# A change to a kernel

A Trainium2 kernel in Tile for eight cores. Each change is traced through the code before it is run; then its result is given, and at the end why.

## The inputs

From the reference program:

~~~python
D_MODEL = 1024
BATCH = 1
SEQ = 512
DEPTH = 1
CHUNK = 64
D_SC = D_MODEL
SC_WIDTH = 3
D_CF = D_MODEL
CF_WIDTH = 31
D_POOL = D_MODEL
POOL_WINDOWS = (2, 4, 8, 16)
N_POOL_GROUPS = len(POOL_WINDOWS)
POOL_GROUP = D_POOL // N_POOL_GROUPS
N_BRANCHES = 3
SPLITS = np.cumsum([D_SC, D_SC, D_SC, D_CF, D_CF, D_POOL]).tolist()
IN_COLS = 3 * D_SC + 2 * D_CF + D_POOL + N_BRANCHES * D_MODEL
N_EXPERTS = 32
TOP_K = 4
D_FF = D_MODEL
SWIGLU_LIMIT = 7.0
SWIGLU_ALPHA = 1.702
EXPERT_BLOCK = 128
NORM_EPS = 1e-6
LN_EPS = 1e-5
N_MOD = 6
kernel_name = "hybrid_conv_pool_moe_streaming_block"
_drawn_inputs = setup_float32
def setup_float32(seed: int = 0) -> dict:
    key = jax.random.key(0)
    ks = jax.random.split(key, 32)
    f32 = jnp.float32
    d = D_MODEL
    def nrm(k, shape, scale):
        return jax.random.normal(k, shape, f32) * scale
    def gain(k, shape):
        return 1.0 + 0.05 * jax.random.normal(k, shape, f32)
    return {
        "x": nrm(ks[0], (BATCH, SEQ, d), 1.0),
        "c": nrm(ks[1], (BATCH, d), 1.0),
        "ada_w": nrm(ks[2], (DEPTH, d, N_MOD * d), 0.5 * d ** -0.5),
        "ada_b": nrm(ks[3], (DEPTH, N_MOD * d), 0.01),
        "mix_pre_g": gain(ks[4], (DEPTH, d)),
        "mix_post_g": gain(ks[5], (DEPTH, d)),
        "w_in": nrm(ks[6], (DEPTH, d, IN_COLS), d ** -0.5),
        "sc_conv": nrm(ks[7], (DEPTH, SC_WIDTH, D_SC), SC_WIDTH ** -0.5),
        "sc_out": nrm(ks[8], (DEPTH, D_SC, d), D_SC ** -0.5),
        "cf_conv": nrm(ks[9], (DEPTH, CF_WIDTH, D_CF), CF_WIDTH ** -0.5),
        "cf_conv_b": nrm(ks[10], (DEPTH, D_CF), 0.01),
        "cf_ln_g": gain(ks[11], (DEPTH, D_CF)),
        "cf_ln_b": nrm(ks[12], (DEPTH, D_CF), 0.01),
        "cf_out": nrm(ks[13], (DEPTH, D_CF, d), D_CF ** -0.5),
        "cf_out_b": nrm(ks[14], (DEPTH, d), 0.01),
        "pool_w": nrm(ks[15], (DEPTH, N_POOL_GROUPS, POOL_GROUP, POOL_GROUP), POOL_GROUP ** -0.5),
        "pool_scale": gain(ks[16], (DEPTH, d)),
        "w_o": nrm(ks[17], (DEPTH, d, d), d ** -0.5),
        "moe_pre_g": gain(ks[18], (DEPTH, d)),
        "moe_post_g": gain(ks[19], (DEPTH, d)),
        "w_router": nrm(ks[20], (DEPTH, d, N_EXPERTS), d ** -0.5),
        "b_router": nrm(ks[21], (DEPTH, N_EXPERTS), 0.01),
        "w_gu": nrm(ks[22], (DEPTH, N_EXPERTS, d, 2 * D_FF), d ** -0.5),
        "b_gu": nrm(ks[23], (DEPTH, N_EXPERTS, 2 * D_FF), 0.01),
        "w_down": nrm(ks[24], (DEPTH, N_EXPERTS, D_FF, d), D_FF ** -0.5),
        "b_down": nrm(ks[25], (DEPTH, N_EXPERTS, d), 0.01),
    }
def setup_float32(seed=0):
    import zlib
    import numpy as np
    out = dict(_drawn_inputs(seed))
    spreads = {}
    factors = {'cf_conv_b': 6.347,
     'cf_ln_g': 4.029,
     'cf_ln_b': 8.0,
     'cf_out_b': 8.0,
     'pool_scale': 2.89,
     'moe_post_g': 3.995,
     'b_router': 3.721,
     'b_gu': 8.0,
     'b_down': 8.0}
    for name, (base, spread) in spreads.items():
        noise = np.random.default_rng([zlib.crc32(name.encode()), seed]).standard_normal(out[name].shape)
        drawn = base * np.exp(spread * noise) if base else spread * noise
        out[name] = __import__('jax').numpy.asarray(drawn.astype(out[name].dtype))
    for name, factor in factors.items():
        out[name] = (out[name] * factor).astype(out[name].dtype)
    return out
def setup_inputs():
    return {k: jnp.asarray(v).astype(jnp.bfloat16) for k, v in setup_float32(0).items()}
~~~

## The kernel

This version passes the check below. Parts that the changes do not touch are left out, as marked.

~~~python
import numpy as np
import concourse.bass as bass
import concourse.tile as tile
from concourse import mybir
AX = ("core_a", "core_b", "hbm")
BF = mybir.dt.bfloat16
F16 = mybir.dt.float16
F32 = mybir.dt.float32
I32 = mybir.dt.int32
ALU = mybir.AluOpType
AF = mybir.ActivationFunctionType
# ... lines 12 to 18 stand in the diff
        "ada_w": (None, AX, None),
        "sc_conv": (None, None, AX),
        "cf_conv": (None, None, AX),
        "cf_conv_b": (None, AX),
        "w_gu": (None, AX, None, None),
        "b_gu": (None, AX, None),
        "w_down": (None, AX, None, None),
    }
def _core_table():
    t = np.zeros((8, 520), np.float32)
    pos = np.arange(1, 513)
    for r in range(8):
        w = (2, 4, 8, 16)[r // 2]
        t[r, :512] = 1.0 / np.minimum(pos, w)
# ... lines 33 to 48 left out
def kernel(tc, ins, outs):
    nc = tc.nc
    G, SP = nc.gpsimd, nc.sync
    V, S, PE = (_InOrder(tc, e) for e in (nc.vector, nc.scalar, nc.tensor))
    out = outs[0]
    ctab = nc.inline_tensor(_core_table(), name="ctab")
    from contextlib import ExitStack
    with ExitStack() as es:
        cp = es.enter_context(tc.sbuf_pool(name="const", bufs=1))
        wp = es.enter_context(tc.sbuf_pool(name="wts", bufs=1))
        pp = es.enter_context(tc.psum_pool(name="ps", bufs=1))
        def mmps(name, dt=F32, shape=(128, 512)):
            return pp.tile(list(shape), dt, name=name, tag="mm", bufs=5)
        def smps(name, dt=F32, shape=(128, 512)):
            return pp.tile(list(shape), dt, name=name, tag="sm", bufs=2)
        K = 1024
# ... lines 65 to 71 stand in the diff
            assert caps[reg][0] <= caps[reg][1], (reg, sz)
            return o
        warm_ps = []
        def warm(n):
            if not warm_ps:
                warm_ps.append(pp.tile([128, 512], F32, name="warm_ps", tag="warm", bufs=1))
                wsrc = cst("wsrc", [128, 512], BF)
                V.memset(wsrc[:], 0.0)
                warm_ps.append(wsrc)
            for _ in range(n):
                PE.matmul(warm_ps[0][:], lhsT=warm_ps[1][:, 0:128], rhs=warm_ps[1][:], start=True, stop=True)
        def rt(reg, name, shape, dt=F32):
            sz = int(np.prod(shape[1:])) * (2 if dt in (BF, F16) else 4)
            return wp.tile(list(shape), dt, name=name, offset=at(reg, sz))
        def cst(name, shape, dt=F32):
            return cp.tile(shape, dt, name=name)
        def tmp(name, shape=(128, 512), dt=F32, bufs=3):
            return cp.tile(list(shape), dt, name=name, tag="tmp%s%d" % (dt, int(np.prod(shape[1:]))), bufs=bufs)
        warm(10)
        pid_sp = SP.partition_id()
        pid_v = V.partition_id()
        prev = []
        def paced(dst, src, depth=3):
            i = SP.dma_start(out=dst, in_=src)
# ... lines 96 to 111 stand in the diff
        V.memset(eps6[:], 1e-6)
        dum = cst("dum", [128, 1])
        def preload(func, src):
# ... lines 115 to 124 stand in the diff
        paced(x_sb[:, 2:4, :], xv[:, 2:4, :])
        vA = cst("vA", [91, 128], BF)
        S.dma_start(out=vA[0:31, :], in_=ins["cf_conv"][0])
        S.dma_start(out=vA[31:34, :], in_=ins["sc_conv"][0])
        S.dma_start(out=vA[34:35, :], in_=ins["cf_conv_b"][:, :])
        S.dma_start(out=vA[35:43, :], in_=ins["mix_pre_g"][0, :].rearrange("(r c) -> r c", c=128))
        S.dma_start(out=vA[43:91, :], in_=ins["ada_b"][0, :].rearrange("(r c) -> r c", c=128))
# ... lines 132 to 135 left out
        tab = rt("PH", "tab", [128, 520])
        paced(tab[:], ctab[bass.ds(pid_sp, 1), :].to_broadcast([128, 520]))
        for h in range(2):
            paced(ada2[:, h * 2048:(h + 1) * 2048], ins["ada_w"][0, :, 2048 + h * 2048:4096 + h * 2048])
        xo = rt("PH", "xo", [64, 1024], BF)
        paced(xo[:], ins["x"][0, bass.ds(pid_sp * 64, 64), :])
        wr = cst("wr", [128, 8, 32], BF)
        br = cst("br", [1, 32], BF)
        bd = cst("bd", [32, 1024], BF)
        sco = wp.tile([128, 8, 1024], BF, name="sco", offset=DN1)
        pw = rt("PH", "pw", [128, 4, 2, 256], BF)
        cfo = wp.tile([128, 8, 1024], BF, name="cfo", offset=GU2)
        wo = wp.tile([128, 8, 1024], BF, name="wo", offset=GU2 + 16 * K)
# ... lines 149 to 155 stand in the diff
        wload(cfo, "cf_out")
        wload(wo, "w_o")
        paced(wr[:], ins["w_router"][0].rearrange("(k p) e -> p k e", p=128))
        paced(br[:], ins["b_router"][:, :])
# ... lines 160 to 170 stand in the diff
        identb = cst("identb", [128, 128], BF)
        identh = cst("identh", [128, 128], F16)
        onesm = cst("onesm", [128, 128], BF)
        ones1 = cst("ones1", [128, 128], BF)
        def rsqrt(o, ms, eps, shape, name):
            def cst(nm, shape, dt=F32):
# ... lines 177 to 186 stand in the diff
            ya = cst(name + "_ya", shape)
            for i in range(2):
                V.scalar_tensor_tensor(out=t1[:], in0=v_[:], scalar=-0.5, in1=cur, op0=ALU.mult, op1=ALU.mult)
                V.tensor_tensor(out=t2[:], in0=t1[:], in1=cur, op=ALU.mult)
                dst = ya[:] if i == 0 else o
                V.scalar_tensor_tensor(out=dst, in0=t2[:], scalar=1.5, in1=cur, op0=ALU.add, op1=ALU.mult)
                cur = dst
        modr1 = cst("modr1", [128, 8, 16])
        modr2 = cst("modr2", [128, 8, 32])
        rc_sa = rt("PH", "rc_sa", [128, 8, 64], F16)
        rc_p = rt("PH", "rc_p", [128, 8, 64], F16)
        rc_v = rt("PH", "rc_v", [128, 8, 64], F16)
        rc_g = [rt("PH", f"rc_g{i}", [128, 8, 64], F16) for i in range(3)]
        gall = cst("gall", [128, 4, 32], F16)
        ccs = {}
        def open_cc(outs_, name):
            cm = tc.collective(replica_groups=GROUPS, shared_outs=[o[:] for o in outs_], sems=len(outs_), stream=name)
            cc = cm.__enter__()
            ccs["cm"], ccs["cc"] = cm, cc
            ccs["sem"] = {id(o): r for o, r in zip(outs_, cc.sems)}
        def close_cc():
            ccs["cm"].__exit__(None, None, None)
        def exch(dst, src, mode, pattern, sizes=None):
            cc, recv = ccs["cc"], ccs["sem"][id(dst)]
            inc = cc.remote_dma_broadcast_einops(dst[:], src, remote_sem=recv, sizes=sizes, **{mode: pattern})
            cc.wait_inc(recv, inc, acquire=[dst[:]])
        open_cc([modr1, modr2, rc_v, rc_sa, rc_p, *rc_g, hall, gall], "mix")
        for t, n in ((onesm, 1.0 / 1024.0), (ones1, 1.0)):
            V.memset(t[:], n)
        sgc = cst("sgc", [128, 1])
        S.activation(out=sgc[:], in_=c_sb[:], func=AF.Sigmoid)
        preload(AF.Sqrt, sgc[:])
        ca = cst("ca", [128, 1], F16)
        V.tensor_tensor(out=ca[:], in0=c_sb[:], in1=sgc[:], op=ALU.mult)
        V.tensor_copy(out=identb[:], in_=identf)
        V.tensor_copy(out=identh[:], in_=identf)
        ssq = cst("ssq", [128, 4])
        srt = cst("srt", [128, 4])
        rst = cst("rst", [128, 4])
        def sq_act(b):
            S.activation(out=junk[:], in_=x_sb[:, b, :], func=AF.Square, scale=1.0 / 32.0, accum_out=ssq[:, b:b + 1])
        def sq_dve(b):
            V.scalar_tensor_tensor(out=xn[:, b, :], in0=x_sb[:, b, :], scalar=1.0 / 1024.0, in1=x_sb[:, b, :], op0=ALU.mult, op1=ALU.mult, accum_out=ssq[:, b:b + 1])
# ... lines 230 to 233 left out
        psv = smps("ps_vA", BF, (128, 128))
        PE.transpose(psv[:, 0:91], vA[:], identb[0:91, 0:91])
        V.tensor_copy(out=vtA[:], in_=psv[:, 0:91])
# ... lines 237 to 239 left out
        ps = smps("ps_mod1", shape=(128, 16))
        for j in range(16):
            PE.matmul(ps[:, j:j + 1], lhsT=ada[:, j * 128:(j + 1) * 128], rhs=ca[:], start=True, stop=True)
        V.tensor_copy(out=modp1[:], in_=ps[:])
        exch(modr1, modp1[:], "repeat", "R p f -> S p R f")
        sq_act(2)
# ... lines 246 to 252 stand in the diff
        for i, nm in enumerate(VB):
            G.dma_start(out=vB[i * 8:i * 8 + 8, :], in_=ins[nm][0, :].rearrange("(r c) -> r c", c=128))
        G.dma_start(out=vB[56:120, :], in_=ins["b_gu"][0].rearrange("e (r c) -> (e r) c", c=128))
        for b in range(4):
            if b < 3:
# ... lines 258 to 263 stand in the diff
        V.tensor_tensor(out=mod[:, 0:16], in0=mod[:, 0:16], in1=ada_b[:, 0:16], op=ALU.add)
        V.scalar_tensor_tensor(out=a1[:], in0=mod[:, 8:16], scalar=1.0, in1=vtA[:, 35:43], op0=ALU.add, op1=ALU.mult)
        for k in range(8):
            ps = mmps("ps_t", F16, (128, 512))
            for b in range(4):
                PE.transpose(ps[:, b * 128:(b + 1) * 128], xn[:, b, k * 128:(k + 1) * 128], identh[:])
            if k % 2 == 0:
                V.tensor_scalar(out=hT[:, k, :], in0=ps[:], scalar1=a1[:, k:k + 1], scalar2=mod[:, k:k + 1], op0=ALU.mult, op1=ALU.add)
            else:
                S.activation(out=hT[:, k, :], in_=ps[:], func=AF.Identity, scale=a1[:, k:k + 1], bias=mod[:, k:k + 1])
        def section(s):
            ps = mmps(f"ps_s{s}")
            for k in range(8):
                PE.matmul(ps[:], lhsT=w_in[:, k, s, :], rhs=hT[:, k, :], start=(k == 0), stop=(k == 7))
            return ps
        vpad = rt("GU1", "vpad", [128, 542], F16)
# ... lines 280 to 290 stand in the diff
        sg = tmp("sg")
        S.activation(out=sg[:], in_=ps_g[:], func=AF.Sigmoid)
        V.tensor_tensor(out=vpad[:, 30:542], in0=ps_a[:], in1=sg[:], op=ALU.mult)
        for j in range(34):
            V.tensor_scalar(out=dg[:, j, :], in0=identb[:], scalar1=vtA[:, j:j + 1], scalar2=None, op0=ALU.mult)
        ps_u = section(5)
        S.copy(out=up_[:, 16:528], in_=ps_u[:])
        ps_c = section(1)
        c_s = tmp("c_s")
        S.copy(out=c_s[:], in_=ps_c[:])
        ps_x = section(2)
        V.tensor_tensor(out=cxp[:, 2:514], in0=ps_x[:], in1=c_s[:], op=ALU.mult)
        ps_cv = mmps("ps_cv")
        for j in range(31):
            PE.matmul(ps_cv[:], lhsT=dg[:, j, :], rhs=vpad[:, j:j + 512], start=(j == 0), stop=(j == 30))
        V.tensor_tensor(out=s2[:, 16:528], in0=up_[:, 16:528], in1=up_[:, 15:527], op=ALU.add)
        V.scalar_tensor_tensor(out=s4[:, 16:528], in0=s2[:, 14:526], scalar=tab[:, 512:513], in1=s2[:, 16:528], op0=ALU.mult, op1=ALU.add)
        V.scalar_tensor_tensor(out=s2[:, 16:528], in0=s4[:, 12:524], scalar=tab[:, 513:514], in1=s4[:, 16:528], op0=ALU.mult, op1=ALU.add)
        V.scalar_tensor_tensor(out=s4[:, 16:528], in0=s2[:, 8:520], scalar=tab[:, 514:515], in1=s2[:, 16:528], op0=ALU.mult, op1=ALU.add)
        V.tensor_tensor(out=s2[:, 16:528], in0=s4[:, 16:528], in1=tab[:, 0:512], op=ALU.mult)
        p_s = rt("GU1", "p_s", [128, 512], F16)
        V.tensor_tensor(out=p_s[:], in0=s2[:, 16:528], in1=up_[:, 16:528], op=ALU.subtract)
        exch(rc_p, p_s[:], "rearrange", "R p (S t) -> S p R t")
        vc = rt("GU1", "vc", [128, 512], F16)
        S.activation(out=vc[:], in_=ps_cv[:], func=AF.Identity, bias=vtA[:, 34:35])
        exch(rc_v, vc[:], "rearrange", "R p (S t) -> S p R t")
        ps_b = section(0)
        b_s = tmp("b_s")
        S.copy(out=b_s[:], in_=ps_b[:])
        ps_c3 = mmps("ps_c3")
        for j in range(3):
            PE.matmul(ps_c3[:], lhsT=dg[:, 31 + j, :], rhs=cxp[:, j:j + 512], start=(j == 0), stop=(j == 2))
        sa = rt("GU1", "sa", [128, 512], F16)
        V.tensor_tensor(out=sa[:], in0=ps_c3[:], in1=b_s[:], op=ALU.mult)
        exch(rc_sa, sa[:], "rearrange", "R p (S t) -> S p R t")
        vtB = cst("vtB", [128, 120])
        ps = smps("ps_vB", BF, (128, 128))
        PE.transpose(ps[:, 0:120], vB[:], identb[0:120, 0:120])
        V.tensor_copy(out=vtB[:], in_=ps[:, 0:120])
        bgu = vtB[:, 56:120].rearrange("p (e f) -> p e f", e=4)
        def vec(nm):
            i = VB.index(nm)
            return vtB[:, i * 8:i * 8 + 8]
        def bc(v8, t=64):
            return v8.unsqueeze(2).to_broadcast([128, 8, t])
        def bt(v, t=64):
            return v.unsqueeze(1).to_broadcast([128, 8, t])
        def r3(t):
            return t[:].rearrange("p (k t) -> p k t", k=8)
        gt_s = [rt("PH", f"gt{i}", [128, 512], F16) for i in range(3)]
        def gate(i):
            ps = section(6 + i)
# ... lines 343 to 348 stand in the diff
        for k in range(8):
# ... lines 350 to 356 stand in the diff
        V.tensor_tensor(out=mu2[:], in0=mu[:, 0:64], in1=mu[:, 0:64], op=ALU.mult)
        var = cst("var", [128, 64])
        V.tensor_tensor(out=var[:], in0=mu[:, 64:128], in1=mu2[:], op=ALU.subtract)
        rln = cst("rln", [128, 64])
        rsqrt(rln[:], var[:], 1e-5, [128, 64], "rl")
        z1 = tmp("z1")
# ... lines 363 to 377 stand in the diff
        S.copy(out=modp2[:], in_=ps[:])
        exch(modr2, modp2[:], "repeat", "R p f -> S p R f")
        def proj(w, rhs, name, brow=None):
            ps = mmps(name)
            for m in range(8):
                for k in range(8):
                    PE.matmul(ps[:, m * 64:(m + 1) * 64], lhsT=w[:, k, m * 128:(m + 1) * 128], rhs=rhs[:, k, :], start=(k == 0), stop=(k == 7 and brow is None))
                if brow is not None:
                    PE.matmul(ps[:, m * 64:(m + 1) * 64], lhsT=brow[:, m * 128:(m + 1) * 128], rhs=ones1[0:1, 0:64], start=False, stop=True)
            return ps
        ps_yc = mmps("ps_yc")
        for m in range(8):
            for kk in range(2):
                PE.matmul(ps_yc[:, m * 64:(m + 1) * 64], lhsT=pw[:, m // 2, kk, (m % 2) * 128:(m % 2) * 128 + 128], rhs=rc_p[:, (m // 2) * 2 + kk, :], start=(kk == 0), stop=(kk == 1))
        ps_ya = proj(sco, rc_sa, "ps_ya")
        yc = tmp("yc")
        V.tensor_tensor(out=r3(yc), in0=r3(ps_yc), in1=bc(vec("pool_scale")), op=ALU.mult)
        xT = cst("xT", [128, 512])
        ps = smps("ps_xT", BF, (128, 512))
        for k in range(8):
            PE.transpose(ps[:, k * 64:(k + 1) * 64], xo[:, k * 128:(k + 1) * 128], identb[0:64, 0:64])
        S.copy(out=xT[:], in_=ps[:])
        V.tensor_reduce(out=mod[:, 16:48], in_=modr2[:].rearrange("p r f -> p f r"), axis=XY.X, op=ALU.add)
        V.tensor_tensor(out=mod[:, 16:48], in0=mod[:, 16:48], in1=ada_b[:, 16:48], op=ALU.add)
        gA = cst("gA", [128, 8])
        V.tensor_tensor(out=gA[:], in0=mod[:, 16:24], in1=vec("mix_post_g"), op=ALU.mult)
        a2 = cst("a2", [128, 8])
        V.scalar_tensor_tensor(out=a2[:], in0=mod[:, 32:40], scalar=1.0, in1=vec("moe_pre_g"), op0=ALU.add, op1=ALU.mult)
        sh2 = mod[:, 24:32]
        gB = cst("gB", [128, 8])
        V.tensor_tensor(out=gB[:], in0=mod[:, 40:48], in1=vec("moe_post_g"), op=ALU.mult)
        base = rt("PH", "base", [128, 512])
        V.tensor_tensor(out=r3(base), in0=r3(yc), in1=rc_g[2][:], op=ALU.mult)
        t2 = tmp("t2")
        V.tensor_tensor(out=r3(t2), in0=r3(ps_ya), in1=rc_g[0][:], op=ALU.mult)
        V.tensor_tensor(out=base[:], in0=base[:], in1=t2[:], op=ALU.add)
        ps_yb = proj(cfo, vn, "ps_yb", cob)
        t3 = tmp("t3")
        V.tensor_tensor(out=r3(t3), in0=r3(ps_yb), in1=rc_g[1][:], op=ALU.mult)
        mT = rt("PH", "mT", [128, 8, 64], F16)
        V.tensor_tensor(out=mT[:].rearrange("p k t -> p (k t)"), in0=t3[:], in1=base[:], op=ALU.add)
        warm(4)
        ps_y = proj(wo, mT, "ps_y")
        def rms_sq(src, name, t=64, between=None):
            sq = cp.tile([128, 8, t], F16, name=name + "_sq", tag="rsq%d" % t, bufs=2 if t < 64 else 1)
# ... lines 423 to 437 left out
        V.tensor_tensor(out=r3(t5), in0=r3(yg), in1=bt(ry[:]), op=ALU.mult)
        x1T = cst("x1T", [128, 512])
        V.tensor_tensor(out=x1T[:], in0=t5[:], in1=xT[:], op=ALU.add)
# ... lines 441 to 443 left out
        V.tensor_tensor(out=r3(t6), in0=r3(xa), in1=bt(rx1[:]), op=ALU.mult)
        h2f = tmp("h2f")
        V.tensor_tensor(out=r3(h2f), in0=r3(t6), in1=bc(sh2), op=ALU.add)
        preload(AF.Exp, rx1[:, 0:1])
        h2T = cst("h2T", [128, 8, 64], F16)
        S.copy(out=h2T[:].rearrange("p k t -> p (k t)"), in_=h2f[:])
        h2lo = cst("h2lo", [128, 8, 64], F16)
        V.tensor_tensor(out=h2lo[:].rearrange("p k t -> p (k t)"), in0=h2f[:], in1=h2T[:].rearrange("p k t -> p (k t)"), op=ALU.subtract)
        ps_h = mmps("ps_h", F16, (64, 1024))
        for k in range(8):
            PE.transpose(ps_h[:, k * 128:(k + 1) * 128], h2T[:, k, :], identh[:])
        ps_l = smps("ps_l", shape=(64, 32))
        for i, t in enumerate((h2T, h2lo)):
            for k in range(8):
                PE.matmul(ps_l[:], lhsT=t[:, k, :], rhs=wr[:, k, :], start=(i == 0 and k == 0), stop=False)
        PE.matmul(ps_l[:], lhsT=ones1[0:1, 0:64], rhs=br[:], start=False, stop=True)
        lg = cst("lg", [64, 32])
        V.tensor_copy(out=lg[:], in_=ps_l[:])
        top8 = cst("top8", [64, 8])
        V.max(out=top8[:], in_=lg[:])
        nmx = cst("nmx", [64, 1])
        V.tensor_scalar(out=nmx[:], in0=top8[:, 0:1], scalar1=-1.0, scalar2=None, op0=ALU.mult)
        ex = cst("ex", [64, 32])
        S.activation(out=ex[:], in_=lg[:], func=AF.Exp, bias=nmx[:])
        em = cst("em", [64, 32])
        V.scalar_tensor_tensor(out=em[:], in0=lg[:], scalar=top8[:, 3:4], in1=ex[:], op0=ALU.is_ge, op1=ALU.mult)
        es_ = cst("es_", [64, 1])
        V.tensor_reduce(out=es_[:], in_=em[:], axis=XY.X, op=ALU.add)
        ri = cst("ri", [64, 1])
        V.reciprocal(out=ri[:], in_=es_[:])
        gts = cst("gts", [64, 32], F16)
        V.tensor_scalar(out=gts[:], in0=em[:], scalar1=ri[:], scalar2=None, op0=ALU.mult)
        exch(gall, gts[:], "repeat", "R (b t) e -> S (R t) b e", sizes={"b": 4, "t": 16})
        h2r = cp.tile([64, 1024], F16, name="h2r", tag="rows", bufs=1)
        S.copy(out=h2r[:, 0:512], in_=ps_h[:, 0:512])
        V.tensor_copy(out=h2r[:, 512:1024], in_=ps_h[:, 512:1024])
        S.activation(out=dum[0:64, :], in_=ex[:, 0:1], func=AF.Sigmoid)
        exch(hall, h2r[:], "repeat", "R (b t) d -> S (R t) b d", sizes={"b": 4, "t": 16})
        ps_gT = smps("ps_gT", F16, (32, 64))
        PE.transpose(ps_gT[:], gts[:], identh[0:64, 0:64])
        gT = cst("gT", [32, 64], F16)
        S.copy(out=gT[:], in_=ps_gT[:])
        load_gu(0)
        load_dn(0)
        load_gu(1)
        load_dn(1)
        load_gu(2)
# ... lines 491 to 641 stand in the diff
        srf = [cst(f"srf{i}", [128, 32]) for i in HF]
        rf = [cst(f"rf{i}", [128, 32]) for i in HF]
# ... lines 644 to 650 stand in the diff
                PE.matmul(ps_f[i][:, k * 32:(k + 1) * 32], lhsT=bd[:, k * 128:(k + 1) * 128], rhs=gT[:, i * 32:(i + 1) * 32], start=True, stop=False)
                for b in range(2):
                    PE.matmul(ps_f[i][:, k * 32 + b * 16:k * 32 + b * 16 + 16], lhsT=yr[i][:, b, k * 128:(k + 1) * 128], rhs=tmask[:], start=False, stop=(b == 1))
            S.activation(out=sqf[i][:].rearrange("p k t -> p (k t)"), in_=ps_f[i][:], func=AF.Square)
            V.tensor_tensor(out=r3(yg2[i]), in0=r3(ps_f[i]), in1=bc(gB[:], 32), op=ALU.mult)
            for k in range(8):
                PE.matmul(ps_n[i][:], lhsT=onesm[:], rhs=sqf[i][:, k, :], start=(k == 0), stop=(k == 7))
            S.activation(out=srf[i][:], in_=ps_n[i][:], func=AF.Sqrt, bias=eps6[:])
        def f2(i):
            V.reciprocal(out=rf[i][:], in_=srf[i][:])
            V.tensor_tensor(out=r3(t7[i]), in0=r3(yg2[i]), in1=bt(rf[i][:], 32), op=ALU.mult)
            V.tensor_tensor(out=ob[i][:], in0=r3(t7[i]), in1=r3(x1T)[:, :, i * 32:(i + 1) * 32], op=ALU.add)
        def f3(i):
# ... lines 664 to 671 stand in the diff
        f3(0)
        f2(1)
        f3(1)
        close_cc()
        ov = out[0].rearrange("(r h p) d -> h p r d", h=2, p=32)
        for i in range(2):
            SP.dma_start(out=ov[i], in_=oall[i][:])
~~~

## The check

Each version is built for the chip and then run in the instruction-level simulator with its race detector on. The run must end, and the outputs must be finite and agree with the reference within bounds. A version can fail by a data race, a semaphore race, a deadlock, NaN or inf, wrong values, a read of memory that it has not written, or a refusal by the build. The simulator fills memory that was never written with NaN and refuses most reads of bytes that still belong to an earlier tile. Tile gives a tile its slot at its first write; tiles of one tag take their slots in the order in which the code first writes them, while other ready work may be reordered; a deadlock over slots is found when the kernel is built.

## Change 1, to the kernel above

~~~diff
--- before.py
+++ after.py
@@ -12,7 +12,8 @@
 XY = mybir.AxisListType
 GROUPS = [list(range(8))]
 C = 128
-CM = 96
+LEV = (64, 128, 192)
+WL = LEV[-1]
 def input_shard_spec():
     return {
         "c": (None, AX),
@@ -65,7 +66,7 @@
         GU0, GU1, GU2, DN0, DN1, PH = 0, 32 * K, 64 * K, 96 * K, 112 * K, 128 * K
         gu_off = [GU0, GU1, GU2, GU0]
         dn_off = [DN0, DN1, DN0, DN1]
-        caps = {"GU0": [GU0, GU0 + 32 * K], "GU1": [GU1, GU1 + 32 * K], "DN0": [DN0, DN0 + 16 * K], "PH": [PH, PH + 40 * K]}
+        caps = {"GU0": [GU0, GU0 + 32 * K], "GU1": [GU1, GU1 + 32 * K], "DN0": [DN0, DN0 + 16 * K], "PH": [PH, PH + 41 * K]}
         def at(reg, sz):
             o = caps[reg][0]
             caps[reg][0] += (sz + 31) // 32 * 32
@@ -96,16 +97,16 @@
             if len(prev) >= depth:
                 tc.add_manual_dep(i.ins, prev[-depth].ins.name, mybir.DependencyInfo(mybir.DependencyClass.Sync, mybir.DependencyReason.DATA), reason="pace")
             prev.append(i)
-        iotah = cst("iotah", [128, C], F16)
+        iotah = cst("iotah", [128, WL], F16)
         acc = rt("PH", "acc", [128, 4, 1024], F16)
         G.memset(acc[:], 0.0)
         hall = rt("PH", "hall", [128, 4, 1024], F16)
         x_sb = rt("GU0", "x_sb", [128, 4, 1024], BF)
         xn = rt("GU0", "xn", [128, 4, 1024], F16)
-        ada = rt("GU0", "ada", [128, 2048], BF)
-        ada2 = rt("GU0", "ada2", [128, 4096], BF)
-        junk = rt("GU0", "junk", [128, 1024], F16)
-        dg = rt("DN0", "dg", [128, 34, 128], BF)
+        dg = rt("GU0", "dg", [128, 34, 128], BF)
+        ada = rt("DN0", "ada", [128, 2048], BF)
+        ada2 = rt("DN0", "ada2", [128, 4096], BF)
+        junk = rt("DN0", "junk", [128, 1024], F16)
         w_in = rt("GU1", "w_in", [128, 8, 9, 128], BF)
         hT = rt("GU1", "hT", [128, 8, 512], F16)
         eps6 = cst("eps6", [128, 1])
@@ -115,10 +116,10 @@
             S.activation(out=dum[0:src.shape[0], :], in_=src, func=func, scale=0.0, bias=eps6[0:src.shape[0], :])
         c_sb = cst("c_sb", [128, 1], BF)
         S.dma_start(out=c_sb[:], in_=ins["c"][:, :].rearrange("a p -> p a"))
-        kt = nc.inline_tensor(np.concatenate([np.eye(128), np.triu(np.ones((128, 128)), 1), np.broadcast_to(np.arange(C), (128, C))], 1).astype(np.float32), name="kt")
-        ktab = cst("ktab", [128, 384])
+        kt = nc.inline_tensor(np.concatenate([np.eye(128), np.triu(np.ones((128, 128)), 1), np.broadcast_to(np.arange(WL), (128, WL))], 1).astype(np.float32), name="kt")
+        ktab = cst("ktab", [128, 256 + WL])
         S.dma_start(out=ktab[:], in_=kt[:, :])
-        identf, utf, iota = ktab[:, 0:128], ktab[:, 128:256], ktab[:, 256:384]
+        identf, utf, iota = ktab[:, 0:128], ktab[:, 128:256], ktab[:, 256:256 + WL]
         xv = ins["x"][0].rearrange("(b p) d -> p b d", p=128)
         paced(x_sb[:, 0:2, :], xv[:, 0:2, :])
         paced(ada[:], ins["ada_w"][0, :, 0:2048])
@@ -149,7 +150,7 @@
         def wload(t, nm):
             for k in range(0, 8, 2):
                 paced(t[:, k:k + 2, :], ins[nm][0, k * 128:(k + 2) * 128, :].rearrange("(k p) n -> p k n", p=128))
-        cob = rt("GU0", "cob", [1, 1024], BF)
+        cob = rt("DN0", "cob", [1, 1024], BF)
         paced(cob[:], ins["cf_out_b"][:, :])
         wload(sco, "sc_out")
         paced(pw[:], ins["pool_w"][0].rearrange("g (k p) n -> p g k n", p=128))
@@ -160,11 +161,11 @@
         paced(bd[:], ins["b_down"][0])
         gu_t, dn_t = {}, {}
         def load_gu(e):
-            t = gu_t[e] = wp.tile([128, 8, 2048], BF, name=f"gu{e}", offset=gu_off[e])
+            t = gu_t[e] = gu_t[0] if e == 3 else wp.tile([128, 8, 2048], BF, name=f"gu{e}", offset=gu_off[e])
             for k in range(8):
                 paced(t[:, k, :], ins["w_gu"][0, e, k * 128:(k + 1) * 128, :])
         def load_dn(e):
-            t = dn_t[e] = wp.tile([128, 8, 1024], BF, name=f"dn{e}", offset=dn_off[e])
+            t = dn_t[e] = dn_t[e - 2] if e > 1 else wp.tile([128, 8, 1024], BF, name=f"dn{e}", offset=dn_off[e])
             for k in range(0, 8, 2):
                 paced(t[:, k:k + 2, :], ins["w_down"][0, e, k * 128:(k + 2) * 128, :].rearrange("(k p) n -> p k n", p=128))
         preload(AF.Sigmoid, eps6[:])
@@ -177,10 +178,8 @@
                 return cp.tile(shape, dt, name=nm, tag="rs%s%d" % (nm[len(name):], shape[1]), bufs=1)
             v_ = cst(name + "_v", shape)
             V.tensor_scalar(out=v_[:], in0=ms, scalar1=eps, scalar2=None, op0=ALU.add)
-            sh = cst(name + "_s", shape, I32)
-            V.tensor_scalar(out=sh[:], in0=v_[:].bitcast(I32), scalar1=1, scalar2=None, op0=ALU.arith_shift_right)
             y = cst(name + "_y", shape, I32)
-            V.tensor_scalar(out=y[:], in0=sh[:], scalar1=-1.0, scalar2=float(0x5F3759DF), op0=ALU.mult, op1=ALU.add)
+            V.tensor_scalar(out=y[:], in0=v_[:].bitcast(I32), scalar1=-0.5, scalar2=float(0x5F3759DF), op0=ALU.mult, op1=ALU.add)
             cur = y[:].bitcast(F32)
             t1 = cst(name + "_t1", shape)
             t2 = cst(name + "_t2", shape)
@@ -246,7 +245,6 @@
         sq_dve(3)
         S.activation(out=srt[:], in_=ssq[:], func=AF.Sqrt, bias=eps6[:])
         V.reciprocal(out=rst[:], in_=srt[:])
-        preload(AF.Sigmoid, srt[:, 0:1])
         warm(8)
         vB = cst("vB", [120, 128], BF)
         VB = ("mix_post_g", "moe_pre_g", "moe_post_g", "cf_ln_g", "cf_ln_b", "cf_out_b", "pool_scale")
@@ -258,6 +256,7 @@
                 V.tensor_scalar(out=xn[:, b, :], in0=x_sb[:, b, :], scalar1=rst[:, b:b + 1], scalar2=None, op0=ALU.mult)
             else:
                 S.activation(out=xn[:, b, :], in_=x_sb[:, b, :], func=AF.Copy, scale=rst[:, b:b + 1])
+        preload(AF.Sigmoid, srt[:, 0:1])
         mod = cst("mod", [128, 48])
         a1 = cst("a1", [128, 8])
         V.tensor_reduce(out=mod[:, 0:16], in_=modr1[:].rearrange("p r f -> p f r"), axis=XY.X, op=ALU.add)
@@ -280,11 +279,11 @@
         V.memset(vpad[:, 0:30], 0.0)
         cxp = rt("GU1", "cxp", [128, 514], F16)
         V.memset(cxp[:, 0:2], 0.0)
-        up_ = rt("DN0", "up_", [128, 528])
+        up_ = rt("GU0", "up_", [128, 528])
         V.memset(up_[:, 0:16], 0.0)
-        s2 = rt("DN0", "s2", [128, 528])
+        s2 = rt("GU0", "s2", [128, 528])
         V.memset(s2[:, 0:16], 0.0)
-        s4 = rt("DN0", "s4", [128, 528])
+        s4 = rt("GU0", "s4", [128, 528])
         V.memset(s4[:, 0:16], 0.0)
         ps_a = section(3)
         ps_g = section(4)
@@ -343,6 +342,7 @@
             S.activation(out=gt_s[i][:], in_=ps[:], func=AF.Sigmoid)
             exch(rc_g[i], gt_s[i][:], "rearrange", "R p (S t) -> S p R t")
         gate(1)
+        gate(0)
         sqv = cp.tile([128, 8, 64], F16, name="sqv", tag="rsq", bufs=1)
         S.activation(out=sqv[:], in_=rc_v[:], func=AF.Square)
         ps_st = smps("ps_st", shape=(128, 128))
@@ -350,7 +350,7 @@
             PE.matmul(ps_st[:, 0:64], lhsT=onesm[:], rhs=rc_v[:, k, :], start=(k == 0), stop=(k == 7))
         for k in range(8):
             PE.matmul(ps_st[:, 64:128], lhsT=onesm[:], rhs=sqv[:, k, :], start=(k == 0), stop=(k == 7))
-        gate(0)
+        gate(2)
         mu = cst("mu", [128, 128])
         V.tensor_copy(out=mu[:], in_=ps_st[:])
         mu2 = cst("mu2", [128, 64])
@@ -363,15 +363,13 @@
         V.tensor_tensor(out=r3(z1), in0=rc_v[:], in1=bt(mu[:, 0:64]), op=ALU.subtract)
         z2 = tmp("z2")
         V.tensor_tensor(out=r3(z2), in0=r3(z1), in1=bt(rln[:]), op=ALU.mult)
-        z3 = tmp("z3")
-        V.tensor_tensor(out=r3(z3), in0=r3(z2), in1=bc(vec("cf_ln_g")), op=ALU.mult)
         z4 = rt("PH", "z4", [128, 512])
-        V.tensor_tensor(out=r3(z4), in0=r3(z3), in1=bc(vec("cf_ln_b")), op=ALU.add)
+        for k in range(8):
+            V.tensor_scalar(out=r3(z4)[:, k, :], in0=r3(z2)[:, k, :], scalar1=vec("cf_ln_g")[:, k:k + 1], scalar2=vec("cf_ln_b")[:, k:k + 1], op0=ALU.mult, op1=ALU.add)
         sz = tmp("sz")
         S.activation(out=sz[:], in_=z4[:], func=AF.Sigmoid)
         vn = rt("PH", "vn", [128, 8, 64], F16)
         V.tensor_tensor(out=vn[:].rearrange("p k t -> p (k t)"), in0=z4[:], in1=sz[:], op=ALU.mult)
-        gate(2)
         ps = smps("ps_mod2", shape=(128, 32))
         for j in range(16, 48):
             PE.matmul(ps[:, j - 16:j - 15], lhsT=ada2[:, (j - 16) * 128:(j - 15) * 128], rhs=ca[:], start=True, stop=True)
@@ -491,151 +489,184 @@
         utb = cst("utb", [128, 128], BF)
         V.tensor_copy(out=utb[:], in_=utf)
         V.tensor_copy(out=iotah[:], in_=iota)
+        pow3 = cst("pow3", [1, 4])
+        for i in range(4):
+            V.memset(pow3[:, i:i + 1], float(3 ** i))
         tmask = cst("tmask", [128, 16], F16)
         V.tensor_reduce(out=tmask[:], in_=identf.rearrange("p (r t) -> p t r", t=16), axis=XY.X, op=ALU.max)
         gl = cst("gl", [128, 4, 4], F16)
         V.tensor_copy(out=gl[:], in_=gall[:, :, bass.ds(pid_v * 4, 4)])
         mk = cst("mk", [128, 16], BF)
         V.tensor_scalar(out=mk[:], in0=gl[:].rearrange("p b e -> p (b e)"), scalar1=0.0, scalar2=None, op0=ALU.is_gt)
-        big = cst("big", [128, 16])
-        V.tensor_scalar(out=big[:], in0=mk[:], scalar1=-10000.0, scalar2=10000.0, op0=ALU.mult, op1=ALU.add)
-        ps_p = smps("ps_p", shape=(128, 20))
+        ps_c = smps("ps_cn", shape=(1, 4))
+        for b in range(4):
+            PE.matmul(ps_c[:], lhsT=ones1[:, 0:1], rhs=mk[:, b * 4:b * 4 + 4], start=(b == 0), stop=(b == 3))
+        ps_p = smps("ps_p", shape=(128, 16))
         for b in range(4):
             for b2 in range(b):
                 PE.matmul(ps_p[:, b * 4:b * 4 + 4], lhsT=ones1[:], rhs=mk[:, b2 * 4:b2 * 4 + 4], start=(b2 == 0), stop=False)
             PE.matmul(ps_p[:, b * 4:b * 4 + 4], lhsT=utb[:], rhs=mk[:, b * 4:b * 4 + 4], start=(b == 0), stop=True)
-        for b in range(4):
-            PE.matmul(ps_p[:, 16:20], lhsT=ones1[:], rhs=mk[:, b * 4:b * 4 + 4], start=(b == 0), stop=(b == 3))
+        cnt = cst("cnt", [1, 5], I32)
+        cf = cst("cf", [1, 4])
+        V.tensor_copy(out=cf[:], in_=ps_c[:])
+        hv = cst("hv", [1, 3, 4])
+        for i in range(2):
+            V.scalar_tensor_tensor(out=hv[:, i, :], in0=cf[:], scalar=float(LEV[i]), in1=pow3[:], op0=ALU.is_gt, op1=ALU.mult)
+        V.tensor_scalar(out=hv[:, 2, :], in0=cf[:], scalar1=float(WL), scalar2=81.0, op0=ALU.is_gt, op1=ALU.mult)
+        hs = cst("hs", [1, 1])
+        V.tensor_reduce(out=hs[:], in_=hv[:].rearrange("p a e -> p (a e)"), axis=XY.X, op=ALU.add)
+        V.tensor_scalar(out=cnt[:, 4:5], in0=hs[:], scalar1=81.0, scalar2=None, op0=ALU.min)
+        V.tensor_copy(out=cnt[:, 0:4], in_=cf[:])
+        big = cst("big", [128, 16])
+        V.tensor_scalar(out=big[:], in0=mk[:], scalar1=-10000.0, scalar2=10000.0, op0=ALU.mult, op1=ALU.add)
         posm = cst("posm", [128, 4, 4])
-        V.tensor_tensor(out=posm[:].rearrange("p b e -> p (b e)"), in0=ps_p[:, 0:16], in1=big[:], op=ALU.add)
-        cnt = cst("cnt", [1, 4], I32)
-        V.tensor_copy(out=cnt[:], in_=ps_p[0:1, 16:20])
+        V.tensor_tensor(out=posm[:].rearrange("p b e -> p (b e)"), in0=ps_p[:], in1=big[:], op=ALU.add)
         close_cc()
-        caps["PH"][0] = PH + 16384 + 0
-        acc_o, offs = None, {}
-        actT = [rt("PH", f"actT{i}", [128, 8, CM], F16) for i in range(2)]
-        offs = {n: at("PH", sz * 2) for n, sz in (("oh", CM * 8), ("XT", CM * 16), ("ohT", 1024), ("gq", CM * 8), ("uq", CM * 8), ("sq", CM * 8), ("yb", 2048))}
-        def mt(name, shape):
-            return wp.tile(shape, F16, name=name, tag=name, bufs=2, offset=offs[name])
-        def st(name, shape, C, dt=F16):
-            if C < CM:
-                return cp.tile(shape[:-1] + [64] if name != "ohT" else shape, dt, name=name + "s", tag=name + "s", bufs=1)
-            return mt(name, shape)
-        def onehot(e, C, pm, oh):
+        caps["PH"][0] = PH + 16384
+        MT = {"XT": (3072, 1), "actT": (3072, 1), "gq": (1024, 2), "uq": (1024, 2), "sq": (1024, 1), "ohT": (1024, 6), "yb": (2048, 4)}
+        offs = {n: at("PH", sz * nb) for n, (sz, nb) in MT.items()}
+        def mt(name):
+            sz, nb = MT[name]
+            return wp.tile([128, sz // 2], F16, name=name, tag=name, bufs=nb, offset=offs[name])
+        def onehot(e, W, pm):
+            oh = tmp("oh")[:].bitcast(F16)[:, 0:4 * W].rearrange("p (b w) -> p b w", b=4)
             for b in range(4):
-                V.tensor_scalar(out=oh[:, b, 0:C], in0=iotah[:, 0:C], scalar1=pm[:, b, e:e + 1], scalar2=None, op0=ALU.is_equal)
-        def dispatch(e, C, oh):
-            XT = st("XT", [128, 8, CM], C)
-            pss = []
-            for h in range(2):
+                V.tensor_scalar(out=oh[:, b, :], in0=iotah[:, 0:W], scalar1=pm[:, b, e:e + 1], scalar2=None, op0=ALU.is_equal)
+            return oh
+        def blocks(W):
+            return [(s, min(128, W - s)) for s in range(0, W, 128)]
+        def dispatch(e, W, oh):
+            kg = min(8, 512 // W)
+            XT = mt("XT")[:, 0:8 * W].rearrange("p (k w) -> p k w", k=8)
+            for g in range(8 // kg):
                 ps = mmps("ps_d")
-                pss.append(ps)
-                for kk in range(4):
-                    k = h * 4 + kk
+                for kk in range(kg):
+                    k = g * kg + kk
                     for b in range(4):
-                        PE.matmul(ps[:, kk * C:(kk + 1) * C], lhsT=hall[:, b, k * 128:(k + 1) * 128], rhs=oh[:, b, 0:C], start=(b == 0), stop=(b == 3))
-            ps_g = smps("ps_gs", shape=(128, 1))
-            for b in range(4):
-                PE.matmul(ps_g[0:C, :], lhsT=oh[:, b, 0:C], rhs=gl[:, b, e:e + 1], start=(b == 0), stop=(b == 3))
-            ps_o = smps("ps_o", F16, (128, 512))
-            for b in range(4):
-                PE.transpose(ps_o[0:C, b * 128:(b + 1) * 128], oh[:, b, 0:C], identh[:])
-            for h in range(2):
-                dst = XT[:, h * 4:(h + 1) * 4, 0:C]
-                pv = pss[h][:, 0:4 * C].rearrange("p (k c) -> p k c", c=C)
-                if h == 0:
+                        PE.matmul(ps[:, kk * W:(kk + 1) * W], lhsT=hall[:, b, k * 128:(k + 1) * 128], rhs=oh[:, b, 0:W], start=(b == 0), stop=(b == 3))
+                dst = XT[:, g * kg:(g + 1) * kg, :]
+                pv = ps[:, 0:kg * W].rearrange("p (k w) -> p k w", w=W)
+                if g % 2 == 0:
                     V.tensor_copy(out=dst, in_=pv)
                 else:
                     S.copy(out=dst, in_=pv)
-            gs = cp.tile([128, 1], F32, name="gs", tag="gs%d" % C, bufs=2 if C == CM else 1)
-            S.copy(out=gs[0:C, :], in_=ps_g[0:C, :])
-            ohT = st("ohT", [128, 512], C)
-            S.copy(out=ohT[0:C, :], in_=ps_o[0:C, :])
+            gs, ohT = [], []
+            for s0, n in blocks(W):
+                ps_g = smps("ps_gs", shape=(128, 1))
+                for b in range(4):
+                    PE.matmul(ps_g[0:n, :], lhsT=oh[:, b, s0:s0 + n], rhs=gl[:, b, e:e + 1], start=(b == 0), stop=(b == 3))
+                ps_o = smps("ps_o", F16, (128, 512))
+                for b in range(4):
+                    PE.transpose(ps_o[0:n, b * 128:(b + 1) * 128], oh[:, b, s0:s0 + n], identh[:])
+                g_ = cp.tile([128, 1], F32, name="gs", tag="gs", bufs=8)
+                S.copy(out=g_[0:n, :], in_=ps_g[0:n, :])
+                o_ = mt("ohT")
+                S.copy(out=o_[0:n, :], in_=ps_o[0:n, :])
+                gs.append(g_)
+                ohT.append(o_)
             return XT, gs, ohT
-        def gate_up(e, C, XT, aT):
+        def gate_up(e, W, XT, mid=None):
             gu = gu_t[e]
-            for q in range(2):
-                gq = mt("gq", [128, 4, CM])[:, :, 0:C]
-                uq = mt("uq", [128, 4, CM])[:, :, 0:C]
+            aT = mt("actT")[:, 0:8 * W].rearrange("p (f w) -> p f w", f=8)
+            jg = min(4, 512 // W)
+            for q in range(8 // jg):
+                gq, uq, sq = (mt(n)[:, 0:jg * W].rearrange("p (j w) -> p j w", j=jg) for n in ("gq", "uq", "sq"))
                 for half, dstt in ((0, gq), (1, uq)):
                     ps = mmps("ps_gu")
-                    for jj in range(4):
-                        j = half * 8 + q * 4 + jj
+                    for jj in range(jg):
+                        j = half * 8 + q * jg + jj
                         for k in range(8):
-                            PE.matmul(ps[:, jj * C:(jj + 1) * C], lhsT=gu[:, k, j * 128:(j + 1) * 128], rhs=XT[:, k, 0:C], start=(k == 0), stop=(k == 7))
-                    for jj in range(4):
-                        j = half * 8 + q * 4 + jj
-                        V.tensor_scalar(out=dstt[:, jj, :], in0=ps[:, jj * C:(jj + 1) * C], scalar1=bgu[:, e, j:j + 1], scalar2=7.0, op0=ALU.add, op1=ALU.min)
-                sq = mt("sq", [128, 4, CM])[:, :, 0:C]
-                S.activation(out=sq, in_=gq, func=AF.Sigmoid, scale=1.702)
+                            PE.matmul(ps[:, jj * W:(jj + 1) * W], lhsT=gu[:, k, j * 128:(j + 1) * 128], rhs=XT[:, k, :], start=(k == 0), stop=(k == 7))
+                    for jj in range(jg):
+                        j = half * 8 + q * jg + jj
+                        V.tensor_scalar(out=dstt[:, jj, :], in0=ps[:, jj * W:(jj + 1) * W], scalar1=bgu[:, e, j:j + 1], scalar2=7.0, op0=ALU.add, op1=ALU.min)
+                    if half == 0:
+                        S.activation(out=sq, in_=gq, func=AF.Sigmoid, scale=1.702)
                 V.tensor_scalar(out=uq, in0=uq, scalar1=-7.0, scalar2=1.0, op0=ALU.max, op1=ALU.add)
                 V.tensor_tensor(out=gq, in0=gq, in1=sq, op=ALU.mult)
-                V.tensor_tensor(out=aT[:, q * 4:(q + 1) * 4, 0:C], in0=gq, in1=uq, op=ALU.mult)
-        def down(e, C, aT, gs):
-            yb = mt("yb", [128, 1024])
-            for h in range(2):
-                ps = mmps("ps_dn")
-                for f in range(8):
-                    PE.matmul(ps[0:C, :], lhsT=aT[:, f, 0:C], rhs=dn_t[e][:, f, h * 512:(h + 1) * 512], start=(f == 0), stop=(f == 7))
-                S.activation(out=yb[0:C, h * 512:(h + 1) * 512], in_=ps[0:C, :], func=AF.Copy, scale=gs[0:C, :])
-            return yb
-        def scatter(C, ohT, yb, after=None):
-            for b in range(4):
+                V.tensor_tensor(out=aT[:, q * jg:(q + 1) * jg, :], in0=gq, in1=uq, op=ALU.mult)
+                if q == 0 and mid:
+                    mid()
+            return aT
+        def down(e, W, aT, gs):
+            ybs = []
+            for i, (s0, n) in enumerate(blocks(W)):
+                yb = mt("yb")
+                pss = [mmps("ps_dn") for h in range(2)]
+                for f0 in (0, 4):
+                    for h in range(2):
+                        for f in range(f0, f0 + 4):
+                            PE.matmul(pss[h][0:n, :], lhsT=aT[:, f, s0:s0 + n], rhs=dn_t[e][:, f, h * 512:(h + 1) * 512], start=(f == 0), stop=(f == 7))
                 for h in range(2):
-                    ps = mmps("ps_sc")
-                    dst = acc[:, b, h * 512:(h + 1) * 512]
-                    PE.matmul(ps[:], lhsT=ohT[0:C, b * 128:(b + 1) * 128], rhs=yb[0:C, h * 512:(h + 1) * 512], start=True, stop=(h == 0))
-                    if h == 0:
-                        V.tensor_tensor(out=dst, in0=ps[:], in1=dst, op=ALU.add)
-                    else:
-                        PE.matmul(ps[:], lhsT=identh[:], rhs=dst, start=False, stop=True)
-                        S.copy(out=dst, in_=ps[:])
-                if after is not None:
-                    after(b)
-        pl = cp.tile([128, 4, 4], F32, name="posl")
-        def overflow(e):
-            V.tensor_scalar(out=pl[:], in0=posm[:], scalar1=float(-CM), scalar2=None, op0=ALU.add)
-            ohs = cp.tile([128, 4, 64], F16, name="ohs", tag="ohs", bufs=1)
-            onehot(e, 64, pl, ohs)
-            with tc.If(cregs[e] > CM):
-                with tc.For_i(0, (cregs[e] - (CM - 63)) // 64):
-                    XT, gs, ohT = dispatch(e, 64, ohs)
-                    aT = actT[(e + 1) % 2]
-                    gate_up(e, 64, XT, aT)
-                    V.tensor_scalar(out=pl[:], in0=pl[:], scalar1=-64.0, scalar2=None, op0=ALU.add)
-                    onehot(e, 64, pl, ohs)
-                    scatter(64, ohT, down(e, 64, aT, gs))
-        mk_yr = lambda: [wp.tile([128, 2, 1024], F16, name=f"yr{i}", offset=GU1 + 4096 * i) for i in range(2)]
-        mk_oall = lambda: [wp.tile([32, 8, 1024], BF, name=f"oall{i}", offset=o) for i, o in enumerate((GU1 + 8192, GU2))]
-        def send(b):
-            if b % 2 == 1:
-                exch(yr[b // 2], acc[:, b - 1:b + 1, :], "rearrange", "R (S t) b d -> S (R t) b d")
-        cregs = [nc.values_load(cnt[0:1, i:i + 1], min_val=0, max_val=512) for i in range(4)]
-        def main_onehot(e):
-            oh = mt("oh", [128, 4, CM])
-            onehot(e, CM, posm, oh)
-            return oh
-        nxt = dispatch(0, CM, main_onehot(0))
-        for e in range(4):
-            XT, gs, ohT = nxt
-            aT = actT[e % 2]
-            oh = main_onehot(e + 1) if e < 3 else None
-            gate_up(e, CM, XT, aT)
-            overflow(e)
-            if e == 3:
-                yr, oall = mk_yr(), mk_oall()
-                open_cc(yr + oall, "out")
-            yb = down(e, CM, aT, gs)
-            if e < 3:
-                nxt = dispatch(e + 1, CM, oh)
-            else:
-                preload(AF.Sqrt, aT[:, 7, 0:1])
-            scatter(CM, ohT, yb, send if e == 3 else None)
+                    S.activation(out=yb[0:n, h * 512:(h + 1) * 512], in_=pss[h][0:n, :], func=AF.Copy, scale=gs[i][0:n, :])
+                ybs.append((n, yb))
+            return ybs
+        def scatter(pairs, first=False, split=True):
+            bl = [(n, o, y) for ohT, ybs in pairs for o, (n, y) in zip(ohT, ybs)]
+            for bp in range(2):
+                for h in range(2):
+                    for b in (2 * bp, 2 * bp + 1):
+                        ps = mmps("ps_sc")
+                        dst = acc[:, b, h * 512:(h + 1) * 512]
+                        act = split and b % 2 == 1
+                        add = act and not first
+                        for i, (n, o, y) in enumerate(bl):
+                            PE.matmul(ps[:], lhsT=o[0:n, b * 128:(b + 1) * 128], rhs=y[0:n, h * 512:(h + 1) * 512], start=(i == 0), stop=(i == len(bl) - 1 and not add))
+                        if add:
+                            PE.matmul(ps[:], lhsT=identh[:], rhs=dst, start=False, stop=True)
+                        if act:
+                            S.copy(out=dst, in_=ps[:])
+                        elif first:
+                            V.tensor_copy(out=dst, in_=ps[:])
+                        else:
+                            V.tensor_tensor(out=dst, in0=ps[:], in1=dst, op=ALU.add)
+        def late_loads(e):
             if e == 0:
                 load_dn(2)
                 load_gu(3)
             if e == 1:
                 load_dn(3)
+        def variant(ws):
+            nxt = dispatch(0, ws[0], oh0)
+            res = {}
+            mids = {2: lambda: scatter([res[0], res[1]], first=True), 3: lambda: scatter([res[2]], split=False)}
+            for e in range(4):
+                XT, gs, ohT = nxt
+                if e < 3:
+                    oh = onehot(e + 1, ws[e + 1], posm)
+                aT = gate_up(e, ws[e], XT, mids.get(e))
+                if e < 3:
+                    nxt = dispatch(e + 1, ws[e + 1], oh)
+                else:
+                    preload(AF.Sqrt, aT[:, 7, 0:1])
+                res[e] = ohT, down(e, ws[e], aT, gs)
+                late_loads(e)
+            scatter([res[3]])
+        def general():
+            V.memset(acc[:], 0.0)
+            pl = cp.tile([128, 4, 4], F32, name="posl", tag="posl", bufs=1)
+            for e in range(4):
+                n = nc.values_load(cnt[0:1, e:e + 1], min_val=0, max_val=512)
+                V.tensor_copy(out=pl[:], in_=posm[:])
+                with tc.For_i(0, (n + 127) // 128):
+                    XT, gs, ohT = dispatch(e, 128, onehot(e, 128, pl))
+                    scatter([(ohT, down(e, 128, gate_up(e, 128, XT), gs))])
+                    V.tensor_scalar(out=pl[:], in0=pl[:], scalar1=-128.0, scalar2=None, op0=ALU.add)
+                late_loads(e)
+        which = nc.values_load(cnt[0:1, 4:5], min_val=0, max_val=81)
+        oh0 = onehot(0, WL, posm)
+        for arm in tc.Switch(which, 82):
+            prev.clear()
+            if arm < 81:
+                variant([LEV[arm // 3 ** e % 3] for e in range(4)])
+            else:
+                general()
+        prev.clear()
+        yr = [gu_t[1][:, 2 * i:2 * i + 2, :].bitcast(F16).rearrange("p a (b d) -> p (a b) d", d=1024)[:, 0:2, :] for i in range(2)]
+        oall = [gu_t[i + 1][0:32, 4:8, :].rearrange("p a (b d) -> p (a b) d", d=1024) for i in range(2)]
+        open_cc(yr + oall, "out")
+        for i in range(2):
+            exch(yr[i], acc[:, 2 * i:2 * i + 2, :], "rearrange", "R (S t) b d -> S (R t) b d")
         HF = range(2)
         ps_f = [mmps("ps_f", shape=(128, 256)) for i in HF]
         sqf = [cst(f"sqf{i}", [128, 8, 32], F16) for i in HF]
@@ -644,7 +675,7 @@
         yg2 = [tmp("yg2", (128, 256)) for i in HF]
         t7 = [tmp("t7", (128, 256)) for i in HF]
         ob = [cst(f"ob{i}", [128, 8, 32], BF) for i in HF]
-        orow = [wp.tile([32, 1024], BF, name=f"orow{i}", offset=GU2 + 16384 + i * 2048) for i in HF]
+        orow = [gu_t[2][0:32, i, 0:1024] for i in HF]
         ps_n = [smps("ps_n", shape=(128, 32)) for i in HF]
         def f1(i):
             for k in range(8):
@@ -664,8 +695,8 @@
             ps_ob = mmps("ps_ob", BF, (32, 1024))
             for k in range(8):
                 PE.transpose(ps_ob[:, k * 128:(k + 1) * 128], ob[i][:, k, :], identb[:])
-            S.copy(out=orow[i][:], in_=ps_ob[:])
-            exch(oall[i], orow[i][:], "repeat", "R p d -> S p R d")
+            S.copy(out=orow[i], in_=ps_ob[:])
+            exch(oall[i], orow[i], "repeat", "R p d -> S p R d")
         f1(0)
         f2(0)
         f1(1)
~~~

### Trace

1. Hunks in order.
   - `LEV`/`WL=192` replace `CM`; the PH cap becomes 41K.
   - `iotah` and `ktab` widen.
   - `dg`, `up_`, `s2`, `s4` move to GU0; `ada`, `ada2`, `junk`, `cob` move to DN0.
   - `gu3`, `dn2`, `dn3` alias the earlier tiles.
   - `rsqrt` drops its shift. The Sigmoid preload moves later. The gates are reordered. `z4` is done by eight tensor_scalars.
   - Counts go to `ps_cn`; `cnt` gains a fifth entry, the arm number.
   - Expert work becomes an 82-arm `tc.Switch`, with new MT slots, `blocks`, and a deferred `scatter`.
   - `yr`, `oall`, `orow` become views of `gu_t[1]` and `gu_t[2]`.

2. Region sums.
   - DN0: 4096+8192+2048+2048 = 16384, exactly the 16K cap.
   - GU0: 8192+8192+8704+3·2112 = 31424, under 32768.
   - PH early: 16384+2080+2048+4096+6144+3072+2048+1024+2048+1024 = 39968, under 41984.
   - PH late: 16384 plus XT 3072, actT 3072, gq 2048, uq 2048, sq 1024, ohT 6144, yb 8192 = 41984, exactly 41K.
   - The const pool loses `ohs`, `XTs`, `ohTs` and the `_s` tile, and gains a few hundred bytes, so it does not grow.
   - The left-out lines could call `rt("DN0", ...)`; the printed calls fit.

3. Does `load_dn(0)` overwrite `ada2` or `cob` too early? `ada2` is last read for `ps_mod2`, and `cob` in `proj(cfo, vn, "ps_yb", cob)`. Both stand in code before `load_dn(0)`, and the tile `dn0` takes its place at its first write, after those releases. `dg` and `up_` are last read before `load_gu(0)` likewise. No early overwrite.

4. `rsqrt`: the int32 bits are read as fp32, times -0.5, plus 0x5F3759DF, written to I32. Rounding costs a few dozen units in a 23-bit mantissa, as the earlier -1.0 form did. Two Newton steps follow. The seed is good.

5. Gates: `gate(0)` now precedes the wait on `rc_v`, and `gate(2)` precedes `mu`. Each gate sends before later reads, and `ps_st` (tag sm) coexists with the mm banks. Every core issues the same order. The `z4` scalars are `[128,1]` fp32 slices of `vtB`, written before. The preload only moves after the `AF.Copy` scaling. Nothing breaks.

6. Arm number: with counts 70, 130, 50, 90, row 0 gives 1,3,0,27 and row 1 gives 0,3,0,0; the sum is 34. Decoding 34: digits 1,2,0,1, hence W = 128,192,64,128. That covers every count. The maximum without overflow is 2·40 = 80. Any count over 192 adds 81, cut by `min` to 81. `pow3` is filled for all four entries. `hv` rows 0, 1, 2 are all written. `cnt[:, 4:5]` and `cnt[:, 0:4]` are both written before the loads.

7. `ps_cn` and `ps_p` occupy two sm banks; both are read out by V before dispatch needs sm. The `ps_p` groups run one after another, so a later start does not disturb a group still open. The Trainium skill's PSUM page says a starting matmul clears bits and not data; finished columns survive.

8. Shapes for each W.
   - W=64: kg=8, 512 columns, one group; jg=4, 256 columns.
   - W=128: kg=4, two groups; jg=4, 512.
   - W=192: kg=2, 384 columns, four groups; jg=2, four q trips, 384.
   - XT and actT hold 1536 elements = 8·192; gq holds 512. All PSUM outputs fit one bank. `blocks(192)` is (0,128),(128,64); every M is at most 128.

9. One-hot: `tmp("oh")` has 2048 bytes, 1024 F16, of which 768 are used at most. All four b slices are written before reading. `oh0` is 192 wide and its columns 0:W are read by each variant. Three slots: `oh0` holds one; oh1, oh2 rotate through two; oh3 waits for oh1, whose last reader `dispatch(1)` is earlier. No cycle.

10. Slot lifetimes at W=192 everywhere, the worst case.
    - ohT: dispatch 0 takes two, dispatch 1 two, dispatch 2 (end of e=1) two, six in all. The mid scatter at e=2, q=0 reads the first four, then dispatch 3 takes two.
    - yb: down 0 and down 1 fill four; the e=2 mid frees four before down 2; the e=3 mid uses res[2].
    - XT has one slot: dispatch(e+1) follows gate_up(e). actT has one: gate_up(e+1) follows down(e).
    - `gs` has eight slots against at most four live.
    - mm: down holds two of five, scatter one at a time.
    Every wait points at an earlier line, so engines run in code order cannot deadlock on slots.

11. Are partial rows read? `yb`, `ohT`, `gs` are written in 0:n and read in 0:n. The first scatter writes every (b,h) of acc with no old read: b even by V, b odd by S with `add` false. Later, the split path adds through `identh`, and `split=False` uses V throughout. The final scatter covers expert 3. The `stop` flag falls on the last block, or on the identity matmul when `add`. The sums are complete.

12. Down interleaves two banks: per bank f runs 0..3 then 4..7, start at f=0 and stop at f=7. Each group has its own bank, so neither clears the other.

13. Late loads: at e=0 `load_dn(2)` writes the dn0 tile after down(0) has read it, and `load_gu(3)` writes gu0 after gate_up(0). At e=1 `load_dn(3)` follows down(1). The reads in gate_up(3), down(2) and down(3) come later on the same tile objects, so tracked accesses order them. `prev.clear()` in every arm stops a pacing wait on a DMA of an untaken arm; another clear follows the loop. The four loads issued before the Switch complete regardless.

14. General arm: acc is zeroed, `pl` is copied per expert, and each trip takes 128 positions then subtracts 128. A count of 200 gives (200+127)//128 = 2 trips. It computes the same result.

15. Output views: `yr[0]` is row k=0 of gu1 and `yr[1]` row k=2, each [128,2,1024]. `oall[0]` is gu1 rows 4:8 on 32 partitions, `oall[1]` gu2 rows 4:8, and `orow` gu2 rows 0 and 1. All are disjoint. Could a peer write before gate_up(1) or gate_up(2) ends here? `open_cc(yr + oall, "out")` now stands after the Switch, so opening the shared outputs comes after those reads as accesses of the same tiles. The `id(dst)` lookup finds the same list objects.

16. Unseen: how `_InOrder` links the engine order between sibling arms lies in the left-out lines, and `tc.Switch` with 82 arms makes a very long program. No printed line shows a failure there.

17. Weighing: no fault was followed to an end. The riskiest new access is the peers' writes into `yr` over live expert weights, closed by `open_cc(yr + oall, "out")` after the Switch. The exact region fits and the slot counts hold. The forecast is a pass, with residual doubt on the arms' build.

Verdict before the run: it passes the check (chance of passing: 73 in 100).

### Result

The version passed the check.

## Why change 1 passed

A near version deadlocked:

~~~text
concourse.bass_interp.DeadlockException: Deadlock detected!
Core 0, ins I-1084, BassTileSwitchBlock from kernel.py::648 deadlocked waiting for instruction I-12312, InstDMACopy from kernel.py::95 to complete in instruction I-1084
Core 0, ins I-1084, BassTileSwitchBlock from kernel.py::648 deadlocked waiting for instruction I-8700, InstDMACopy from kernel.py::95 to complete in instruction I-1084
Core 0, ins I-1084, BassTileSwitchBlock from kernels/ti
~~~

From that version to this one (the hunks that bear on the fault; 11 others are left out):

~~~diff
--- before.py
+++ after.py
@@ -641,14 +651,16 @@
                 with tc.For_i(0, (n + 127) // 128):
                     XT, gs, ohT = dispatch(e, 128, onehot(e, 128, pl))
-                    scatter(128, ohT, down(e, 128, gate_up(e, 128, XT), gs))
+                    scatter([(ohT, down(e, 128, gate_up(e, 128, XT), gs))])
                     V.tensor_scalar(out=pl[:], in0=pl[:], scalar1=-128.0, scalar2=None, op0=ALU.add)
                 late_loads(e)
-        which = nc.values_load(cnt[0:1, 4:5], min_val=0, max_val=16)
+        which = nc.values_load(cnt[0:1, 4:5], min_val=0, max_val=81)
         oh0 = onehot(0, WL, posm)
-        for arm in tc.Switch(which, 17):
-            if arm < 16:
-                variant([WL if arm >> e & 1 else WS for e in range(4)])
+        for arm in tc.Switch(which, 82):
+            prev.clear()
+            if arm < 81:
+                variant([LEV[arm // 3 ** e % 3] for e in range(4)])
             else:
                 general()
+        prev.clear()
         yr = [gu_t[1][:, 2 * i:2 * i + 2, :].bitcast(F16).rearrange("p a (b d) -> p (a b) d", d=1024)[:, 0:2, :] for i in range(2)]
         oall = [gu_t[i + 1][0:32, 4:8, :].rearrange("p a (b d) -> p (a b) d", d=1024) for i in range(2)]
~~~

The place most likely to break is pacing across the arms. `paced` adds a Sync edge, reason "pace", from each load to `prev[-depth]`, and `prev` is a Python list filled while all arms are traced one after another. Each arm calls `late_loads`, which issues 4 + 8 + 4 = 16 paced transfers. With `depth=3`, an arm's first three would therefore name the last three of the arm traced before it. Only one arm is taken.

The line that prevents this is `prev.clear()` at the head of the loop `for arm in tc.Switch(which, 82):`. An arm's first three loads are then unpaced, and later edges stay inside the arm.

The near version had the Switch with no clear, so `prev` ran on from arm to arm. Its message shows I-1084, a BassTileSwitchBlock from `kernel.py::648`, waiting for I-12312 and I-8700, both InstDMACopy from `kernel.py::95`, "to complete in instruction I-1084". The block waits for copies inside itself. Line 95 of the first kernel is the `SP.dma_start` of `paced`, so the copies are paced loads; the message names neither their arms nor the dependent load.

The rule, from the code and the message: a manual dependency must not name an instruction of a sibling arm. The clear after the loop guards no printed `paced` call; the near version lacked both clears, and no run of a version that lacks only this one is shown.

On a chip. No chip run of this version is shown, and a pass in the simulator leaves that open.

The trace in hindsight. The forecast was right. Step 13 decided it: it names `prev.clear()` as stopping a pacing wait on a load of an untaken arm, which is what the near version lacked.

One false count, step 13: "The four loads issued before the Switch". Five are printed: `load_gu(0)`, `load_dn(0)`, `load_gu(1)`, `load_dn(1)`, `load_gu(2)`, or 3·8 + 2·4 = 32 transfers.

Step 17 ranks the peers' writes into `yr` as riskiest; the near run points to pacing. Step 15's order through `open_cc` rests on builder behaviour not printed. Step 2's DN0 sum and step 16 lean on left-out lines. The pass settles for the simulator the exact 41K region, the slot counts and the 82-arm build.

To carry over. When paced loads move into Switch arms, check whether Python state such as `prev` carries an instruction from one arm into the next arm's manual dependency, and find the line that resets it per arm.
